# A change to a kernel

A Trainium2 kernel in Tile for eight cores. Each change is traced through the code before it is run; then its result is given, and at the end why.

## The reference

~~~python
import math
import jax, jax.numpy as jnp
from jax import lax
import numpy as np
D_MODEL = 1024
BATCH = 1
SEQ = 1024
DEPTH = 1
CHUNK = 64
D_MIX = D_MODEL
A_HEADS = 8
A_HEAD_DIM = 64
A_WIDTH = A_HEADS * A_HEAD_DIM
IDX_HEADS = 8
IDX_DIM = 32
TOPK_MAX = 256
B_HEADS = 4
B_KEY_DIM = 64
B_VAL_DIM = 128
B_WIDTH = B_HEADS * B_VAL_DIM
B_KEY_WIDTH = B_HEADS * B_KEY_DIM
GATE_RANK = 16
GATE_NORMALIZER = 16.0
N_BUCKETS = 32
MAX_DISTANCE = 128
D_FF = ((8 * D_MODEL + 3 * 256 - 1) // (3 * 256)) * 256
EPS = 1e-6
NEG = -1e30
SPLIT_SIZES = (
    A_WIDTH, A_WIDTH, A_WIDTH,
    IDX_HEADS * IDX_DIM, IDX_DIM, IDX_HEADS,
    B_KEY_WIDTH, B_KEY_WIDTH, B_WIDTH,
    GATE_RANK, B_WIDTH,
)
D_IN = sum(SPLIT_SIZES)
kernel_name = "hymba_dsa_gla_streaming_block"
def rmsnorm(x, g):
    xf = x.astype(jnp.float32)
    y = xf * lax.rsqrt(jnp.mean(xf * xf, axis=-1, keepdims=True) + EPS)
    return (y * g.astype(jnp.float32)).astype(x.dtype)
def t5_bucket(rel):
    half = N_BUCKETS // 2
    max_exact = half // 2
    ret = jnp.where(rel > 0, half, 0)
    n = jnp.abs(rel)
    nf = jnp.maximum(n, 1).astype(jnp.float32)
    large = max_exact + (jnp.log(nf / max_exact) / math.log(MAX_DISTANCE / max_exact)
                         * (half - max_exact)).astype(jnp.int32)
    large = jnp.minimum(large, half - 1)
    return ret + jnp.where(n < max_exact, n, large)
def dsa_mixer(q, k, v, q_idx, k_idx, w_idx, rel_bias):
    bsz, seq = q.shape[0], q.shape[1]
    topk = min(TOPK_MAX, seq // 4)
    n_blk = seq // CHUNK
    key_pos = jnp.arange(seq)
    k_idx_f = k_idx.astype(jnp.float32)
    def block(args):
        n, qb, qib, wb = args
        limit = (n + 1) * CHUNK
        qpos = n * CHUNK + jnp.arange(CHUNK)
        dots = jax.nn.relu(jnp.einsum('bqhd,bsd->bqhs', qib.astype(jnp.float32), k_idx_f)
                           * IDX_DIM ** -0.5)
        score = jnp.einsum('bqhs,bqh->bqs', dots, wb.astype(jnp.float32) * IDX_HEADS ** -0.5)
        score = jnp.where(key_pos[None, None, :] < limit, score, NEG)
        _, sel = lax.top_k(score, topk)
        valid = sel < limit
        kg = jax.vmap(lambda kb, ib: kb[ib])(k, sel)
        vg = jax.vmap(lambda vb, ib: vb[ib])(v, sel)
        bias = rel_bias[t5_bucket(sel - qpos[None, :, None])]
        logits = (jnp.einsum('bqhd,bqkhd->bqhk', qb, kg).astype(jnp.float32) * A_HEAD_DIM ** -0.5
                  + jnp.swapaxes(bias, 2, 3).astype(jnp.float32))
        logits = jnp.where(valid[:, :, None, :], logits, NEG)
        p = jax.nn.softmax(logits, axis=-1).astype(v.dtype)
        return jnp.einsum('bqhk,bqkhd->bqhd', p, vg)
    def to_blocks(t):
        return jnp.swapaxes(t.reshape(bsz, n_blk, CHUNK, *t.shape[2:]), 0, 1)
    out = lax.map(block, (jnp.arange(n_blk), to_blocks(q), to_blocks(q_idx), to_blocks(w_idx)))
    return jnp.swapaxes(out, 0, 1).reshape(bsz, seq, A_WIDTH)
def gla_mixer(q, k, v, log_a):
    bsz, seq, nh, dk = q.shape
    nc = seq // CHUNK
    def chunks(t):
        return t.astype(jnp.float32).reshape(bsz, nc, CHUNK, nh, -1).transpose(1, 0, 3, 2, 4)
    qc = chunks(q) * dk ** -0.5
    kc, vc, gc = chunks(k), chunks(v), chunks(log_a)
    bcum = jnp.cumsum(gc, axis=3)
    blast = bcum[..., -1:, :]
    q_in = qc * jnp.exp(bcum)
    k_in = kc * jnp.exp(-bcum)
    k_dec = kc * jnp.exp(blast - bcum)
    causal = jnp.tril(jnp.ones((CHUNK, CHUNK), dtype=bool))
    att = jnp.where(causal, jnp.einsum('nbhtd,nbhsd->nbhts', q_in, k_in), 0.0)
    o_intra = jnp.einsum('nbhts,nbhsv->nbhtv', att, vc)
    def step(state, inp):
        qi, kd, vv, bl = inp
        o = jnp.einsum('bhtd,bhdv->bhtv', qi, state)
        state = state * jnp.exp(bl)[:, :, 0, :, None] + jnp.einsum('bhsd,bhsv->bhdv', kd, vv)
        return state, o
    s0 = jnp.zeros((bsz, nh, dk, vc.shape[-1]), jnp.float32)
    _, o_inter = lax.scan(step, s0, (q_in, k_dec, vc, blast))
    o = o_intra + o_inter
    return o.transpose(1, 0, 3, 2, 4).reshape(bsz, seq, nh, -1)
def setup_float32(seed: int = 0) -> dict:
    key = jax.random.key(0)
    ks = jax.random.split(key, 16)
    f32 = jnp.float32
    nrm = lambda k, shape, s: jax.random.normal(k, shape, f32) * s
    return {
        "x": nrm(ks[0], (BATCH, SEQ, D_MODEL), 1.0),
        "norm_mix": 1.0 + nrm(ks[1], (DEPTH, D_MODEL), 0.02),
        "w_in": nrm(ks[2], (DEPTH, D_MODEL, D_IN), D_MODEL ** -0.5),
        "w_gate_up": nrm(ks[3], (DEPTH, GATE_RANK, B_KEY_WIDTH), GATE_RANK ** -0.5),
        "b_gate": nrm(ks[4], (DEPTH, B_KEY_WIDTH), 0.01),
        "gla_norm": 1.0 + nrm(ks[5], (DEPTH, B_WIDTH), 0.02),
        "w_out": nrm(ks[6], (DEPTH, D_MIX, D_MODEL), D_MIX ** -0.5),
        "rel_bias": nrm(ks[7], (N_BUCKETS, A_HEADS), 0.2),
        "norm_ffn": 1.0 + nrm(ks[8], (DEPTH, D_MODEL), 0.02),
        "w_ffn_gate": nrm(ks[9], (DEPTH, D_MODEL, D_FF), D_MODEL ** -0.5),
        "w_ffn_up": nrm(ks[10], (DEPTH, D_MODEL, D_FF), D_MODEL ** -0.5),
        "w_ffn_down": nrm(ks[11], (DEPTH, D_FF, D_MODEL), D_FF ** -0.5),
        "norm_final": 1.0 + nrm(ks[12], (D_MODEL,), 0.02),
    }
def reference_float32(x, norm_mix, w_in, w_gate_up, b_gate, gla_norm, w_out, rel_bias,
              norm_ffn, w_ffn_gate, w_ffn_up, w_ffn_down, norm_final):
    bsz, seq, _ = x.shape
    offsets = [int(o) for o in np.cumsum(SPLIT_SIZES)[:-1]]
    for l in range(DEPTH):
        h = rmsnorm(x, norm_mix[l])
        proj = h @ w_in[l]
        (qa, ka, va, qi, ki, wi, qb, kb, vb, gdown, ogate) = jnp.split(proj, offsets, axis=-1)
        o_a = dsa_mixer(qa.reshape(bsz, seq, A_HEADS, A_HEAD_DIM),
                        ka.reshape(bsz, seq, A_HEADS, A_HEAD_DIM),
                        va.reshape(bsz, seq, A_HEADS, A_HEAD_DIM),
                        qi.reshape(bsz, seq, IDX_HEADS, IDX_DIM), ki, wi, rel_bias)
        log_a = jax.nn.log_sigmoid((gdown @ w_gate_up[l] + b_gate[l]).astype(jnp.float32)) / GATE_NORMALIZER
        o_b = gla_mixer(qb.reshape(bsz, seq, B_HEADS, B_KEY_DIM),
                        kb.reshape(bsz, seq, B_HEADS, B_KEY_DIM),
                        vb.reshape(bsz, seq, B_HEADS, B_VAL_DIM),
                        log_a.reshape(bsz, seq, B_HEADS, B_KEY_DIM))
        o_b = rmsnorm(o_b, gla_norm[l].reshape(B_HEADS, B_VAL_DIM)).reshape(bsz, seq, B_WIDTH)
        o_b = (o_b * jax.nn.silu(ogate.astype(jnp.float32))).astype(x.dtype)
        mix = jnp.concatenate([o_a.astype(x.dtype), o_b], axis=-1) @ w_out[l]
        x = x + mix
        h = rmsnorm(x, norm_ffn[l])
        x = x + (jax.nn.silu(h @ w_ffn_gate[l]) * (h @ w_ffn_up[l])) @ w_ffn_down[l]
    return rmsnorm(x, norm_final)
_drawn_inputs = setup_float32
def setup_float32(seed=0):
    import zlib
    import numpy as np
    out = dict(_drawn_inputs(seed))
    spreads = {}
    factors = {'b_gate': 8.0, 'gla_norm': 6.463, 'rel_bias': 4.689, 'norm_ffn': 4.352, 'norm_final': 2.89}
    for name, (base, spread) in spreads.items():
        noise = np.random.default_rng([zlib.crc32(name.encode()), seed]).standard_normal(out[name].shape)
        drawn = base * np.exp(spread * noise) if base else spread * noise
        out[name] = __import__('jax').numpy.asarray(drawn.astype(out[name].dtype))
    for name, factor in factors.items():
        out[name] = (out[name] * factor).astype(out[name].dtype)
    return out
def setup_inputs():
    return {k: jnp.asarray(v).astype(jnp.bfloat16) for k, v in setup_float32(0).items()}
def reference(**inputs):
    out = reference_float32(**{k: v.astype(jnp.float32) for k, v in inputs.items()})
    return jax.tree.map(lambda v: v.astype(jnp.bfloat16), out)
~~~

## The kernel

This version passes the check below. Parts that the changes do not touch are left out, as marked.

~~~python
import math
from contextlib import ExitStack
import ml_dtypes
import numpy as np
import concourse.bass as bass
import concourse.tile as tile
from concourse import mybir
F32 = mybir.dt.float32
BF = mybir.dt.bfloat16
AF = mybir.ActivationFunctionType
ALU = mybir.AluOpType
AX = mybir.AxisListType
PSUM = bass.MemoryType.PSUM
NEG = -1e30
GROUP = [list(range(8))]
EPS = 1e-6
C_QA, C_KA, C_VA, C_QI, C_KI, C_WI, C_QB, C_KB, C_VB, C_GD, C_OG, C_END = (
    0, 512, 1024, 1536, 1792, 1824, 1832, 2088, 2344, 2856, 2872, 3384)
def input_shard_spec():
    return {"x": (None, ("core_a", "core_b", "hbm"), None)}
def _bucket(rel):
    n = np.abs(rel)
    nf = np.maximum(n, 1).astype(np.float32)
    large = 8 + (np.log(nf / np.float32(8)) / np.float32(math.log(16)) * np.float32(8)).astype(np.int32)
    return np.where(rel > 0, 16, 0) + np.where(n < 8, n, np.minimum(large, 15))
NR = 7
# ... lines 27 to 32 left out
    ident = np.concatenate([np.eye(128), np.eye(128)[::-1]], axis=1).astype(np.float32)
# ... lines 34 to 65 left out
def kernel(tc, ins, outs):
# ... lines 67 to 76 left out
    V, S, G, T, SP = nc.vector, nc.scalar, nc.gpsimd, nc.tensor, nc.sync
    with ExitStack() as es:
        pool = es.enter_context(tc.tile_pool(name="p", bufs=1))
        wk2 = es.enter_context(tc.tile_pool(name="wk2", bufs=2))
        big = es.enter_context(tc.tile_pool(name="big", bufs=1))
        psa = es.enter_context(tc.tile_pool(name="psa", bufs=2, space=PSUM))
        psb = es.enter_context(tc.tile_pool(name="psb", bufs=4, space=PSUM))
        dram = es.enter_context(tc.tile_pool(name="dr", bufs=1, space=bass.MemoryType.DRAM))
        E_ = mybir.EngineType
        es.enter_context(tc.manual_schedule(engines={E_.PE, E_.Activation, E_.DVE, E_.Pool, E_.SP}))
        def sb(shape, dt, name):
            return pool.tile(shape, dt, name=name)
        def pa(name="pa"):
            return psa.tile([128, 1024], F32, name=name, tag="pa")
        def pb(name="pb"):
            return psb.tile([128, 512], F32, name=name, tag="pb")
        def pt(name="pt"):
            return psb.tile([128, 512], F32, name=name, tag="pb")[:].bitcast(BF).rearrange("p (k r) -> p k r", k=8)
        done = []
        def after(later, earlier):
            tc.add_manual_dep(later.ins, earlier.ins.name, mybir.DependencyInfo(mybir.DependencyClass.Sync, mybir.DependencyReason.DATA), reason="load order")
# ... lines 98 to 103 left out
        def rt(reg, shape, dt, name, at=None):
            n = 1
            for d in shape[1:]:
                n *= d
            nbytes = (n * (4 if dt == F32 else 2) + 31) // 32 * 32
            if at is not None:
                return big.tile(shape, dt, name=name, offset=at)
            t_ = big.tile(shape, dt, name=name, offset=cur[reg])
            cur[reg] += nbytes
            assert cur[reg] <= lim[reg], (reg, name, cur[reg] - lim[reg])
            return t_
        def load(out, in_, lag=2):
            d_ = SP.dma_start(out=out, in_=in_)
            if len(done) >= lag:
                after(d_, done[-lag])
            done.append(d_)
            return d_
        def small(out, in_):
            return SP.dma_start(out=out, in_=in_)
        woff = [A0]
        def win(c0, c1, name):
            n = c1 - c0
            t_ = big.tile([128, 8, n], BF, name=name, offset=woff[0])
            woff[0] += (8 * n * 2 + 31) // 32 * 32
            return t_, w_in[0, :, c0:c1].rearrange("(k p) c -> p k c", p=128)
        wz = sb([128, 512], BF, "wz")
        V.memset(wz[:].bitcast(F32), 0.0)
        def keep_hot(n, dst, dep=None):
            for i in range(n):
                m_ = T.matmul(dst, lhsT=wz[:, 0:128], rhs=wz[:], start=True, stop=True)
                if dep is not None and i == 0:
                    after(m_, dep)
        hot0 = pb("hot0")
        keep_hot(9, hot0[:])
        warm = sb([1, 2], F32, "warm")
        V.memset(warm[:, 0:1], 1.0)
        S.activation(out=warm[:, 1:2], in_=warm[:, 0:1], func=AF.Exp)
        xt = sb([128, 1024], BF, "xt")
        small(xt[:], ins["x"][0, :, :])
        gbc = rt("B", [128, 1024], BF, "gbc")
        small(gbc[:], ins["norm_mix"][0, :].partition_broadcast(128))
        ident = sb([128, 128], BF, "ident")
        small(ident[:], id_d[:, 0:128])
        w_idx, src = win(C_QI, C_QB, "w_idx")
        small(w_idx[:], src)
        w_gd, src = win(C_GD, C_OG, "w_gd")
        small(w_gd[:], src)
        wgu = sb([16, 256], BF, "wgu")
        small(wgu[:], ins["w_gate_up"][0, :, :])
        bgt = sb([1, 256], BF, "bgt")
        small(bgt[:], ins["b_gate"][0:1, :])
        flt = sb([128, 88], F32, "flt")
        SP.dma_start(out=flt[:], in_=fl_d[bass.ds(pid, 1), :, :].rearrange("o p c -> (o p) c"))
        oht = rt("B", [32, 384], BF, "oht")
        small(oht[:], oh_d[:, :])
# ... lines 159 to 163 left out
        small(tiet[:], tie_d[:, :])
        vmt = sb([128, 1024], BF, "vmt")
        SP.dma_start(out=vmt[:], in_=vm_d[bass.ds(pid, 1), :, :].rearrange("o p c -> (o p) c"))
        cft = sb([128, 385], F32, "cft")
        small(cft[:], cf_d[:, :])
# ... lines 169 to 176 left out
        qz = rt("E", [128, 8, 128], BF, "qz")
        gz = rt("C", [128, 2, 4, 128], BF, "gz")
        epsn = sb([128, 2], F32, "epsn")
        V.memset(epsn[:, 0:1], -0.5)
        V.memset(epsn[:, 1:2], 0.5)
        onesf = sb([128, 128], F32, "onesf")
        V.memset(onesf[:], 1.0)
        ones2 = sb([2, 128], BF, "ones2")
        V.memset(ones2[:], 1.0)
        V.memset(kib[:, 0:7, :].bitcast(F32), 0.0)
        V.memset(qz[:].bitcast(F32), 0.0)
        G.memset(gz[:].bitcast(F32), 0.0)
        def rstd_of(ss, n, name):
            r_ = sb(list(ss.shape), F32, name + "_r")
            V.tensor_scalar(out=r_[:], in0=ss, scalar1=n * EPS, scalar2=None, op0=ALU.add)
            G.tensor_tensor(out=r_[:], in0=r_[:], in1=epsn[:, 0:1].to_broadcast(list(ss.shape)), op=ALU.pow)
            return r_
        def scaled_transpose(xg, r_, name, hT):
            dg = sb([128, 128], F32, name + "_dg")
            p1 = pt()
            for k in range(8):
                T.transpose(p1[:, k, :], xg[:, k * 128:(k + 1) * 128], ident[:])
            V.tensor_scalar(out=dg[:], in0=ident[:], scalar1=r_[:, 0:1], scalar2=32.0, op0=ALU.mult, op1=ALU.mult)
            prb = pb()
            T.matmul(prb[:, 0:128], lhsT=onesf[:], rhs=dg[:], start=True, stop=True)
            rb = sb([128, 128], F32, name + "_rb")
            S.copy(out=rb[:], in_=prb[:, 0:128])
            hot0 = pb("hot0")
            keep_hot(4, hot0[:])
            for q in range(4):
                V.tensor_tensor(out=hT[:, q * 2:q * 2 + 2, :], in0=p1[:, q * 2:q * 2 + 2, :], in1=rb[:].unsqueeze(1).to_broadcast([128, 2, 128]), op=ALU.mult)
        sq = rt("B", [128, 1024], BF, "sq")
        ss0 = sb([128, 1], F32, "ss0")
        S.activation(out=sq[:], in_=xt[:], func=AF.Square, accum_out=ss0[:])
        xg = rt("B", [128, 1024], BF, "xg")
        V.tensor_tensor(out=xg[:], in0=xt[:], in1=gbc[:], op=ALU.mult)
        r0 = rstd_of(ss0[:], 1024, "r0")
        hT = rt("B", [128, 8, 128], BF, "hT")
        scaled_transpose(xg, r0, "r0", hT)
        wki4 = rt("B", [128, 8, 128], BF, "wki4")
        for c in range(4):
            (G.tensor_copy if c % 2 else S.copy)(out=wki4[:, :, c * 32:(c + 1) * 32], in_=w_idx[:, :, 256:288])
        pk = pb()
        for k in range(8):
            T.matmul(pk[:, 0:128], lhsT=wki4[:, k, :], rhs=hT[:, k, :], start=(k == 0), stop=(k == 7))
        kis = rt("B", [128, 128], BF, "kis")
        S.copy(out=kis[:], in_=pk[:, 0:128])
        dmy = sb([128, 4], F32, "dmy")
        S.copy(out=dmy[:, 0:1], in_=kis[:, 0:1])
        S.copy(out=dmy[:, 1:2], in_=dmy[:, 0:1])
        gate2 = S.copy(out=dmy[:, 2:3], in_=dmy[:, 1:2])
        after(load(w_b[:, 4:8, :], src_b[:, 4:8, :]), gate2)
        w_vb, src = win(C_VB, C_GD, "w_vb")
        for kk in (0, 4):
            load(w_vb[:, kk:kk + 4, :], src[:, kk:kk + 4, :])
        with tc.collective(replica_groups=GROUP, shared_outs=[kib[:, 7:15, :]], sems=1) as cc:
            (rs,) = cc.sems
# ... lines 234 to 239 left out
            gd = sb([16, 128], BF, "gd")
            S.copy(out=gd[:], in_=pgd[0:16, 0:128])
            pn = pb()
            T.matmul(pn[0:8, 0:384], lhsT=rbt[:], rhs=oht[:], start=True, stop=True)
            nbs = sb([8, 384], BF, "nbs")
            S.copy(out=nbs[:], in_=pn[0:8, 0:384])
            pz = pb()
            T.matmul(pz[:, 0:256], lhsT=gd[:], rhs=wgu[:], start=True, stop=False)
            T.matmul(pz[:, 0:256], lhsT=ones2[0:1, :], rhs=bgt[:], start=False, stop=True)
            pq = pb()
            for t in range(2):
# ... lines 251 to 254 left out
            za = rt("B", [128, 256], F32, "za")
            S.activation(out=za[:], in_=pz[:, 0:256], func=AF.Abs)
            ze = rt("B", [128, 256], F32, "ze")
            S.activation(out=ze[:], in_=za[:], func=AF.Exp, scale=-1.0)
            zl = rt("B", [128, 256], F32, "zl")
            S.activation(out=zl[:], in_=ze[:], func=AF.Ln, bias=1.0)
            qT = rt("B", [128, 2, 128], BF, "qT")
            V.tensor_copy(out=qT[:], in_=pq[:, 0:256].rearrange("p (t r) -> p t r", t=2))
# ... lines 263 to 268 left out
            for h in range(8):
                V.tensor_scalar(out=dw[:, h, :], in0=ident[:], scalar1=wi[:, 0, h // 4, h % 4:h % 4 + 1], scalar2=None, op0=ALU.mult)
            nbd = dram.tile([8, 384], BF, name="nbd")
            SP.dma_start(out=nbd[:], in_=nbs[:])
            w_k, src = win(C_KA, C_VA, "w_k")
            for kk in (0, 4):
                load(w_k[:, kk:kk + 4, :], src[:, kk:kk + 4, :])
            nbv = nbd[:]
            skew = bass.AP(nbv.tensor, nbv.offset, [[1, 128], [384, 8], [1, 256]])
            SP.dma_start(out=nb[:], in_=skew)
            w_v, src = win(C_VA, C_QI, "w_v")
            for kk in (0, 4):
                load(w_v[:, kk:kk + 4, :], src[:, kk:kk + 4, :])
            w_q, src = win(C_QA, C_KA, "w_q")
            for kk in (0, 4):
                load(w_q[:, kk:kk + 4, :], src[:, kk:kk + 4, :])
# ... lines 285 to 293 left out
        V.tensor_copy(out=kwin[:], in_=kib[:, bass.ds(pid, 8), :])
        zm = rt("B", [128, 256], F32, "zm")
        V.tensor_scalar(out=zm[:], in0=pz[:, 0:256], scalar1=-1.0, scalar2=0.0, op0=ALU.mult, op1=ALU.max)
        sp = rt("B", [128, 256], F32, "sp")
        V.tensor_add(out=sp[:], in0=zm[:], in1=zl[:])
        S.activation(out=dmy[:, 3:4], in_=zl[:, 0:1], func=AF.Exp, scale=0.0)
# ... lines 300 to 328 left out
        def add_pair(u):
            for i in range(2):
                c, t, j = units[u + i]
                T.matmul(x_[c][:], lhsT=dw[:, 4 * t + j, :], rhs=rls[u + i][:], start=False, stop=(t == 1 and j == 3))
# ... lines 333 to 348 left out
        jv = rt("D", [128, 1024], BF, "jv", at=D1 + 8320)
        ja = rt("D", [128, 1024], BF, "ja", at=D1 + 10368)
        xs = rt("E", [128, 1024], F32, "xs")
        me = sb([128, 2], F32, "me")
        mm = sb([128, 2], F32, "mm")
        def stats(c):
            S.activation(out=ja[:, c * 512:(c + 1) * 512], in_=x_[c][:], func=AF.Square, accum_out=s12[:, 2 + c:3 + c])
        def to_sbuf(c):
            cs = slice(c * 512, (c + 1) * 512)
            V.tensor_tensor(out=xs[:, cs], in0=x_[c][:], in1=vmt[:, cs], op=ALU.add)
        stats(0)
        to_sbuf(0)
        V.tensor_tensor_reduce(out=rsw[:], in0=rsum[:], in1=wi[:].rearrange("p c t j -> p (c t j)"), op0=ALU.mult, op1=ALU.add, scale=1.0, scalar=0.0, accum_out=s12[:, 0:1])
# ... lines 362 to 364 left out
        wr = wrr[:, 0:NR + 1, :]
        ws = wrr[:, NR + 1:2 * NR + 1, :]
        wd = wrr[:, 2 * NR + 1:3 * NR + 1, :]
        tb = sb([128, 2], F32, "tb")
# ... lines 369 to 372 left out
        V.tensor_add(out=s12[:, 1:2], in0=s12[:, 2:3], in1=s12[:, 3:4])
        V.tensor_tensor(out=me[:], in0=s12[:, 0:2], in1=flt[:, 8:10], op=ALU.mult)
        V.scalar_tensor_tensor(out=sg_[:], in0=me[:, 0:1], scalar=me[:, 0:1], in1=me[:, 1:2], op0=ALU.mult, op1=ALU.subtract)
        V.tensor_scalar(out=sg_[:], in0=sg_[:], scalar1=-1.0, scalar2=0.0, op0=ALU.mult, op1=ALU.max)
        G.tensor_tensor(out=sg_[:], in0=sg_[:], in1=epsn[:, 1:2], op=ALU.pow)
        to_sbuf(1)
        V.tensor_scalar(out=mm[:], in0=flt[:, 16:18], scalar1=me[:, 0:1], scalar2=None, op0=ALU.mult)
        V.scalar_tensor_tensor(out=tb[:], in0=flt[:, 13:15], scalar=sg_[:, 0:1], in1=mm[:], op0=ALU.mult, op1=ALU.add)
        V.tensor_scalar(out=wrr[:].rearrange("p n c -> p (n c)"), in0=flt[:, 24:24 + 2 * (3 * NR + 1)], scalar1=sg_[:, 0:1], scalar2=None, op0=ALU.mult)
# ... lines 382 to 387 left out
        S.activation(out=ed[:], in_=pc[:, 0:256], func=AF.Exp)
        S.activation(out=dc[:], in_=pc[:, 768:770], func=AF.Exp)
        def proj(w, n, out):
            for k in range(8):
                T.matmul(out, lhsT=hT[:, k, :], rhs=w[:, k, 0:n], start=(k == 0), stop=(k == 7))
        def projT(w, out):
            for t in range(4):
                for k in range(8):
                    T.matmul(out[:, t * 128:(t + 1) * 128], lhsT=w[:, k, t * 128:(t + 1) * 128], rhs=hT[:, k, :], start=(k == 0), stop=(k == 7))
        def h_pre():
            S.activation(out=eb[:], in_=pc[:, 256:512], func=AF.Exp)
            G.tensor_copy(out=sts[:, 256:258], in_=dc[:])
            G.tensor_tensor(out=sts[:, 258:260], in0=dc[:], in1=sts[:, 256:258], op=ALU.subtract)
            st_["qk"], st_["vb"] = pb(), pb()
            proj(w_b, 512, st_["qk"][:])
            proj(w_vb, 512, st_["vb"][:])
        def h0():
            S.copy(out=kb[:], in_=st_["qk"][:, 256:512])
            S.mul(out=qb[:], in_=st_["qk"][:, 0:256], mul=0.125)
            G.tensor_tensor(out=kd[:], in0=kb[:], in1=ed[:], op=ALU.mult)
            G.tensor_tensor(out=g4[:, 0, :], in0=qb[:], in1=eb[:], op=ALU.mult)
        def h1():
            S.copy(out=vb[:], in_=st_["vb"][:])
            S.activation(out=ec[:], in_=pc[:, 512:768], func=AF.Exp)
            G.tensor_tensor(out=g4[:, 1, :], in0=qb[:], in1=ec[:], op=ALU.mult)
            pS = pb()
            st_["S"] = pS
            for h in range(4):
                T.matmul(pS[(h % 2) * 64:(h % 2) * 64 + 64, (h // 2) * 128:(h // 2) * 128 + 128], lhsT=kd[:, h * 64:(h + 1) * 64], rhs=vb[:, h * 128:(h + 1) * 128], start=True, stop=True)
            st_["k"] = pb()
            projT(w_k, st_["k"])
        def h2():
            S.copy(out=sts[:, 0:256], in_=st_["S"][:, 0:256])
            S.copy(out=ks[:], in_=st_["k"][:].rearrange("p (t r) -> p t r", t=4))
            st_["v"] = pb()
            proj(w_v, 512, st_["v"][:])
        def h3():
            S.copy(out=vs[:], in_=st_["v"][:])
            S.activation(out=en[:], in_=pc[:, 512:768], func=AF.Exp, scale=-1.0)
            G.tensor_tensor(out=g4[:, 2, :], in0=kb[:], in1=en[:], op=ALU.mult)
            st_["q"] = pb()
            projT(w_q, st_["q"])
        def q_half(half):
            S.mul(out=qz[:].rearrange("p (t e) r -> p t e r", e=2)[half * 64:(half + 1) * 64, :, half, :],
                  in_=st_["q"][half * 64:(half + 1) * 64, :].rearrange("p (t r) -> p t r", t=4), mul=0.125)
        def gz_half(e):
            S.copy(out=gz[:].rearrange("p a (t e) r -> p a t e r", e=2)[e * 64:e * 64 + 64, :, :, e, :],
                   in_=st_["p5"][e * 64:e * 64 + 64, 0:4, :].rearrange("p (a t) r -> p a t r", a=2))
        def h4():
            q_half(0)
            p5 = pt()
            st_["p5"] = p5
            for a in range(3):
                for t in range(2):
                    T.transpose(p5[:, a * 2 + t, :], g4[:, a, t * 128:(t + 1) * 128], ident[:])
            S.copy(out=gk[:], in_=p5[:, 4:6, :])
            st_["og"] = pb()
            proj(w_og, 512, st_["og"][:])
        def h5():
            q_half(1)
            gz_half(0)
        def h6():
            gz_half(1)
            st_["att"] = pb()
            for h in range(4):
                T.matmul(st_["att"][:, h * 128:(h + 1) * 128], lhsT=gk[:, h // 2, :], rhs=gz[:, 1, h, :], start=True, stop=True)
            S.copy(out=att0[:], in_=st_["att"][:].rearrange("p (h t) -> p h t", h=4))
        def h_end():
            S.activation(out=oe[:], in_=st_["og"][:], func=AF.Tanh, scale=0.5)
            S.copy(out=og[:], in_=st_["og"][:])
        st_ = {}
        qb = rt("B", [128, 256], F32, "qb")
# ... lines 460 to 471 left out
        str_ = rt("D", [128, 8, 260], BF, "str_", at=D1 + 4096)
        thr = sb([128, 1], F32, "thr")
        def probe(i):
            st_["probe"] = V.tensor_scalar(out=jv[:], in0=xs[:], scalar1=tb[:, 0:1], scalar2=None, op0=ALU.is_ge, op1=ALU.add, accum_out=cA[:])
            S.activation(out=ja[:], in_=xs[:], func=AF.Sign, bias=tb[:, 1:2], accum_out=cB[:])
        base = [sb([128, 2], F32, f"base{i}") for i in range(2)]
        def rounds(i, hook):
            probe(i)
            (G if i < 4 else V).tensor_tensor(out=base[i % 2][:], in0=tb[:], in1=wd[:, i, :], op=ALU.add)
            if hook:
                hook()
            if i >= 4:
                keep_hot(5, hot2[:, 0:512], st_["probe"])
            V.tensor_scalar(out=pa_[:], in0=cA[:], scalar1=255.5, scalar2=None, op0=ALU.is_ge)
            V.scalar_tensor_tensor(out=pb_[:], in0=cB[:], scalar=-512.5, in1=pa_[:], op0=ALU.is_ge, op1=ALU.add)
            V.scalar_tensor_tensor(out=tb[:], in0=ws[:, i, :], scalar=pb_[:, 0:1], in1=base[i % 2][:], op0=ALU.mult, op1=ALU.add)
        hot2 = pa("hot2")
        h_pre()
        KV = [kbuf[:, 7:15, :, :], vbuf[:, 7:15, :]]
# ... lines 491 to 496 left out
        with tc.collective(replica_groups=GROUP, shared_outs=KV + [str_[:]], sems=2) as cc:
            rs, rkv = cc.sems
            rounds(2, h2)
            inc_s = cc.remote_dma_broadcast_einops(str_[:], sts[:], remote_sem=rs, repeat="R p f -> S p R f")
            inc = cc.remote_dma_broadcast_einops(kbuf[:, 7:15, :, :].rearrange("p s t r -> p s (t r)"), ks[:].rearrange("p t r -> p (t r)"), remote_sem=rkv, repeat="R p f -> S p R f")
# ... lines 502 to 504 left out
            d0 = dm[:, 0, 0:7, :]
            G.tensor_scalar(out=d0, in0=str_[:, 1:8, 256:258], scalar1=-1.0, scalar2=None, op0=ALU.add)
            G.tensor_tensor(out=d0, in0=d0, in1=str_[:, 1:8, 258:260], op=ALU.add)
            G.tensor_tensor(out=d0, in0=d0, in1=flt[:, 1:8].unsqueeze(2).to_broadcast([128, 7, 2]), op=ALU.mult)
            G.tensor_scalar(out=d0, in0=d0, scalar1=1.0, scalar2=None, op0=ALU.add)
            G.tensor_tensor(out=dm[:, 1, 0:7, :], in0=dm[:, 0, 0:7, :], in1=dm[:, 0, 1:8, :], op=ALU.mult)
            G.tensor_tensor(out=dm[:, 2, 0:7, :], in0=dm[:, 1, 0:7, :], in1=dm[:, 1, 2:9, :], op=ALU.mult)
            G.tensor_tensor(out=dm[:, 0, 0:7, :], in0=dm[:, 2, 0:7, :], in1=dm[:, 2, 4:11, :], op=ALU.mult)
            G.tensor_tensor(out=cj[:], in0=dm[:, 0, 0:7, :], in1=flt[:, 0:7].unsqueeze(2).to_broadcast([128, 7, 2]), op=ALU.mult)
            G.tensor_tensor(out=dcj[:], in0=ident[:].unsqueeze(1).to_broadcast([128, 14, 128]), in1=cj[:].rearrange("p j t -> p (j t)").unsqueeze(2).to_broadcast([128, 14, 128]), op=ALU.mult)
            cc.wait_inc(rkv, inc, acquire=KV)
            rounds(4, h4)
            rounds(5, h5)
            rounds(6, h6)
        cur["A"] = A0
        w_o = rt("A", [128, 8, 1024], BF, "w_o")
        src = ins["w_out"][0, :, :].rearrange("(k p) c -> p k c", p=128)
        for kk in range(0, 8, 2):
            load(w_o[:, kk:kk + 2, :], src[:, kk:kk + 2, :])
        cnt = sb([128, 1], F32, "cnt")
        hi = sb([128, 1], F32, "hi")
        V.scalar_tensor_tensor(out=hi[:], in0=wr[:, NR, 0:1], scalar=3.5, in1=tb[:, 0:1], op0=ALU.mult, op1=ALU.add)
        st_["cnt"] = V.tensor_scalar(out=jv[:], in0=xs[:], scalar1=hi[:, 0:1], scalar2=None, op0=ALU.is_gt, op1=ALU.add, accum_out=cnt[:])
        h_end()
        oab = sb([128, 1024], BF, "oab")
        stb = sb([128, 2, 128], BF, "stb")
        oss = sb([128, 4], F32, "oss")
        obs = rt("D", [128, 512], F32, "obs", at=D1 + 12416)
        G.affine_select(out=att[:], in_=att0[:], pattern=[[0, 4], [1, 128]], base=0, channel_multiplier=-1, compare_op=ALU.is_ge, fill=0.0)
        G.tensor_tensor(out=og[:], in0=og[:], in1=glg[:], op=ALU.mult)
        G.tensor_scalar(out=oe[:], in0=oe[:], scalar1=0.5 * math.sqrt(128.0), scalar2=0.5 * math.sqrt(128.0), op0=ALU.mult, op1=ALU.add)
        G.tensor_tensor(out=og[:], in0=og[:], in1=oe[:], op=ALU.mult)
        def gla_state(pq_):
            for t in range(2):
                for j in range(7):
                    T.matmul(pq_[:, t * 128:(t + 1) * 128], lhsT=dcj[:, 2 * j + t, :], rhs=str_[:, j, t * 128:(t + 1) * 128], start=(j == 0), stop=(j == 6))
            S.copy(out=stb[:], in_=pq_[:, 0:256].rearrange("p (t v) -> p t v", t=2))
        def gla_out(pob):
            for h in range(4):
                T.matmul(pob[:, h * 128:(h + 1) * 128], lhsT=att[:, h, :], rhs=vb[:, h * 128:(h + 1) * 128], start=True, stop=False)
                T.matmul(pob[:, h * 128:(h + 1) * 128], lhsT=gz[:, 0, h, :], rhs=stb[:, h // 2, :], start=False, stop=True)
            S.copy(out=obs[:], in_=pob[:])
            for h in range(4):
                S.activation(out=ja[:, h * 128:(h + 1) * 128], in_=obs[:, h * 128:(h + 1) * 128], func=AF.Square, accum_out=oss[:, h:h + 1])
            G.tensor_tensor(out=og[:], in0=obs[:], in1=og[:], op=ALU.mult)
        def gla_norm():
            orr = rstd_of(oss[:], 128, "orr")
            G.tensor_tensor(out=oab[:, 512:1024].rearrange("p (h d) -> p h d", h=4), in0=og[:].rearrange("p (h d) -> p h d", h=4),
                            in1=orr[:].unsqueeze(2).to_broadcast([128, 4, 128]), op=ALU.mult)
        hot3 = pb("hot3")
        lgs, prs = [None] * 8, [None] * 8
        def logits(h):
            ps = pa()
            lgs[h] = ps
            for c in range(2):
                T.matmul(ps[:, c * 512:(c + 1) * 512], lhsT=qz[:, h, :], rhs=kbuf[:, bass.ds(pid + 4 * c, 4), h // 2, :], start=True, stop=(c == 0))
            T.matmul(ps[:, 768:1024], lhsT=flip_[:], rhs=nb[:, h, :], start=False, stop=True)
        logits(0)
        logits(1)
        keep_hot(3, hot3[:], st_["cnt"])
        gla_state(pb())
        gla_out(pb())
        gla_norm()
        t2 = rt("D", [128, 1024], F32, "t2", at=D1)
        V.scalar_tensor_tensor(out=t2[:], in0=jv[:], scalar=2.0 * NEG, in1=xs[:], op0=ALU.mult, op1=ALU.add)
        m8 = sb([128, 8], F32, "m8")
        ix = sb([128, 1], F32, "ix")
        V.tensor_scalar(out=ix[:], in0=cnt[:], scalar1=-1.0, scalar2=255.0, op0=ALU.mult, op1=ALU.add)
        V.tensor_scalar(out=ix[:], in0=ix[:], scalar1=0.0, scalar2=7.0, op0=ALU.max, op1=ALU.min)
        keep_hot(5, hot3[:], V.max(out=m8[:], in_=t2[:]))
        oh8 = sb([128, 8], F32, "oh8")
        V.scalar_tensor_tensor(out=oh8[:], in0=flt[:, 80:88], scalar=ix[:, 0:1], in1=m8[:], op0=ALU.is_equal, op1=ALU.mult)
        V.tensor_reduce(out=thr[:], in_=oh8[:], axis=AX.X, op=ALU.add)
        V.tensor_tensor(out=thr[:], in0=thr[:], in1=flt[:, 12:13], op=ALU.min)
        madd = rt("E", [128, 1024], BF, "madd")
        V.tensor_scalar(out=madd[:], in0=xs[:], scalar1=thr[:, 0:1], scalar2=NEG, op0=ALU.is_lt, op1=ALU.mult)
        den = sb([128, 8], F32, "den")
        rden = sb([128, 8], F32, "rden")
        mx = sb([128, 8], F32, "mx")
        oT = sb([128, 8, 128], BF, "oT")
        po, pm = pb("po"), [pb("pm"), pb("pm")]
        pp = pt()
        def masked_max(h):
            ps = lgs[h]
            V.tensor_tensor_reduce(out=ps[:], in0=ps[:], in1=madd[:], op0=ALU.add, op1=ALU.min, scale=-1.0, scalar=3e38, accum_out=mx[:, h:h + 1])
        def exps(h):
            prs[h] = rt("D", [128, 1024], BF, f"pr{h}", at=D1 + (h % 2) * 2048)
            S.activation(out=prs[h][:], in_=lgs[h][:], func=AF.Exp, bias=mx[:, h:h + 1], scale=-1.0, accum_out=den[:, h:h + 1])
        def flip_p(h):
            for s in range(8):
                T.transpose(pp[:, s, :], prs[h][:, s * 128:(s + 1) * 128], ident[:])
        def evac_p(h):
            prT = wk2.tile([128, 8, 128], BF, name="prT")
            if h == 7:
                S.copy(out=prT[:, 0:3, :], in_=pp[:, 0:3, :])
                V.tensor_copy(out=prT[:, 3:8, :], in_=pp[:, 3:8, :])
            else:
                V.tensor_copy(out=prT[:], in_=pp[:])
            return prT
        def weighted(h, prT):
            for s in range(8):
                T.matmul(po[:, h * 64:(h + 1) * 64], lhsT=prT[:, s, :], rhs=vbuf[:, bass.ds(pid + s, 1), h * 64:(h + 1) * 64], start=(s == 0), stop=(s == 7))
        def heads_out(h0, h1):
            V.reciprocal(out=rden[:, h0:h1], in_=den[:, h0:h1])
            V.tensor_tensor(out=oab[:, h0 * 64:h1 * 64].rearrange("p (h d) -> p h d", d=64), in0=po[:, h0 * 64:h1 * 64].rearrange("p (h d) -> p h d", d=64),
                            in1=rden[:, h0:h1].unsqueeze(2).to_broadcast([128, h1 - h0, 64]), op=ALU.mult)
        def out_proj(ks_, first, last):
            for i, k in enumerate(ks_):
                T.transpose(pp[:, i, :], oab[:, k * 128:(k + 1) * 128], ident[:])
            S.copy(out=oT[:, ks_[0]:ks_[-1] + 1, :], in_=pp[:, 0:len(ks_), :])
            for c in range(2):
                if first:
                    T.matmul(pm[c][:], lhsT=ident[:], rhs=xt[:, c * 512:(c + 1) * 512], start=True, stop=False)
                for k in ks_:
                    T.matmul(pm[c][:], lhsT=oT[:, k, :], rhs=w_o[:, k, c * 512:(c + 1) * 512], start=False, stop=(last and k == ks_[-1]))
        masked_max(0)
        masked_max(1)
        exps(0)
        prT = [None] * 8
        for h in range(8):
            if h < 7:
                exps(h + 1)
            if h < 6:
                logits(h + 2)
            flip_p(h)
            if h < 6:
                masked_max(h + 2)
            prT[h] = evac_p(h)
            if h > 0:
                weighted(h - 1, prT[h - 1])
            if h == 2:
                out_proj([4, 5], True, False)
            if h == 4:
                out_proj([6, 7], False, False)
        heads_out(0, 6)
        weighted(7, prT[7])
        out_proj([0, 1, 2], False, False)
        heads_out(6, 8)
        out_proj([3], False, True)
        keep_hot(2, po[:])
        cur["D"] = D1
        ss1 = sb([128, 2], F32, "ss1")
        x1 = rt("D", [128, 1024], F32, "x1")
        h2 = rt("D", [128, 1024], BF, "h2")
        h2T = rt("D", [128, 8, 128], BF, "h2T")
        for c in range(2):
            cs = slice(c * 512, (c + 1) * 512)
            S.activation(out=vmt[:, cs], in_=pm[c][:], func=AF.Square, accum_out=ss1[:, c:c + 1])
            V.tensor_tensor(out=h2[:, cs], in0=pm[c][:], in1=nfb[:, cs], op=ALU.mult)
            for k in range(4 * c, 4 * c + 4):
                T.transpose(pp[:, k, :], h2[:, k * 128:(k + 1) * 128], ident[:])
            V.tensor_copy(out=h2T[:, 4 * c:4 * c + 4, :], in_=pp[:, 4 * c:4 * c + 4, :])
            keep_hot(1, po[:])
        V.tensor_tensor(out=ss1[:, 0:1], in0=ss1[:, 0:1], in1=ss1[:, 1:2], op=ALU.add)
        r1 = rstd_of(ss1[:, 0:1], 1024, "r1")
        V.tensor_scalar(out=r1[:], in0=r1[:], scalar1=32.0, scalar2=None, op0=ALU.mult)
        S.activation(out=dmy[:, 3:4], in_=r1[:], func=AF.Silu)
        for c in range(2):
            V.tensor_copy(out=x1[:, c * 512:(c + 1) * 512], in_=pm[c][:])
        gut, wdt = [], []
        cur["B"] = B0
        cur["E"] = D0 + 19456
        for c in range(11):
            w_ = rt("A" if c < 4 else "B" if c < 10 else "E", [128, 8, 512], BF, f"gu{c}")
            load(w_[:, :, 0:256], ins["w_ffn_gate"][0, :, c * 256:(c + 1) * 256].rearrange("(k p) c -> p k c", p=128), lag=4)
            load(w_[:, :, 256:512], ins["w_ffn_up"][0, :, c * 256:(c + 1) * 256].rearrange("(k p) c -> p k c", p=128), lag=4)
            gut.append(w_)
        for c in range(11):
            d_ = big.tile([128, 2, 1024], BF, name=f"wd{c}", offset=C0 + c * 4096)
            load(d_[:], ins["w_ffn_down"][0, c * 256:(c + 1) * 256, :].rearrange("(k p) c -> p k c", p=128), lag=4)
            wdt.append(d_)
        aT = rt("D", [128, 22, 128], BF, "aT")
        acts = [None] * 11
        def flip(c):
            p8 = pt()
            for f in range(2):
                T.transpose(p8[:, f, :], acts[c][:, f * 128:(f + 1) * 128], ident[:])
            S.copy(out=aT[:, 2 * c:2 * c + 2, :], in_=p8[:, 0:2, :])
        for c in range(11):
            pg = pb()
            for k in range(8):
                T.matmul(pg[:], lhsT=h2T[:, k, :], rhs=gut[c][:, k, :], start=(k == 0), stop=(k == 7))
            if c:
                flip(c - 1)
            sg = wk2.tile([128, 256], F32, name="sg")
            S.activation(out=sg[:], in_=pg[:, 0:256], func=AF.Silu, scale=r1[:, 0:1])
            acts[c] = wk2.tile([128, 256], BF, name="act")
            V.scalar_tensor_tensor(out=acts[c][:], in0=pg[:, 256:512], scalar=r1[:, 0:1], in1=sg[:], op0=ALU.mult, op1=ALU.mult)
        flip(10)
        py = [pb("py"), pb("py")]
        for c in range(2):
            for f in range(22):
                T.matmul(py[c][:], lhsT=aT[:, f, :], rhs=wdt[f // 2][:, f % 2, c * 512:(c + 1) * 512], start=(f == 0), stop=(f == 21))
        cur["A"] = A0
        ya = rt("A", [128, 8, 1024], BF, "ya")
        x2 = rt("A", [128, 1024], F32, "x2")
        ym = rt("A", [128, 1024], BF, "ym")
        nlb = rt("A", [128, 1024], BF, "nlb")
        small(nlb[:], ins["norm_final"][:].partition_broadcast(128))
        ss2 = sb([128, 2], F32, "ss2")
        for c in range(2):
            cs = slice(c * 512, (c + 1) * 512)
            V.tensor_tensor(out=x2[:, cs], in0=py[c][:], in1=x1[:, cs], op=ALU.add)
            S.activation(out=vmt[:, cs], in_=x2[:, cs], func=AF.Square, accum_out=ss2[:, c:c + 1])
            V.tensor_tensor(out=x1[:, cs], in0=x2[:, cs], in1=nlb[:, cs], op=ALU.mult)
        V.tensor_tensor(out=ss2[:, 0:1], in0=ss2[:, 0:1], in1=ss2[:, 1:2], op=ALU.add)
        r2 = rstd_of(ss2[:, 0:1], 1024, "r2")
        r2b = sb([128, 1], F32, "r2b")
        S.mul(out=r2b[:], in_=r2[:], mul=32.0)
        V.tensor_scalar(out=ym[:, 0:640], in0=x1[:, 0:640], scalar1=r2[:, 0:1], scalar2=32.0, op0=ALU.mult, op1=ALU.mult)
        S.activation(out=ym[:, 640:1024], in_=x1[:, 640:1024], func=AF.Copy, scale=r2b[:, 0:1])
        with tc.collective(replica_groups=GROUP, shared_outs=[ya[:]], sems=1) as cc:
            (rs,) = cc.sems
# ... lines 718 to 721 left out
~~~

## The check

Each version is built for the chip and then run in the instruction-level simulator with its race detector on. The run must end, and the outputs must be finite and agree with the reference within bounds. A version can fail by a data race, a semaphore race, a deadlock, NaN or inf, wrong values, a read of memory that it has not written, or a refusal by the build. The simulator fills memory that was never written with NaN and refuses most reads of bytes that still belong to an earlier tile. Tile gives a tile its slot at its first write; tiles of one tag take their slots in the order in which the code first writes them, while other ready work may be reordered; a deadlock over slots is found when the kernel is built. The race detector takes semaphore waits and drains, with what follows from them, as order. Queue order serves between TensorE's matmuls and transposes, except in the row-tile case below; on another engine it does not order a compute instruction's write after an earlier compute instruction's read, whatever the distance. It also counts as data races, when nothing orders them, two engines on one PSUM bank and 32-partition quadrant, reads included; two matmuls from different row tiles of one tiling mode into one bank and quadrant; and two Pool instructions in which different Q7 cores both read or both write the same 16 partitions, the cores being counted from each operand's start partition. A wait on an engine's compute instruction covers its earlier compute instructions. Most reads of SBUF or PSUM bytes last written under another tensor's name are refused, padding included.

## Change 1, to the kernel above

~~~diff
--- before.py
+++ after.py
@@ -186,9 +186,9 @@
         V.memset(kib[:, 0:7, :].bitcast(F32), 0.0)
         V.memset(qz[:].bitcast(F32), 0.0)
         G.memset(gz[:].bitcast(F32), 0.0)
-        def rstd_of(ss, n, name):
+        def rstd_of(ss, n, name, eng=V):
             r_ = sb(list(ss.shape), F32, name + "_r")
-            V.tensor_scalar(out=r_[:], in0=ss, scalar1=n * EPS, scalar2=None, op0=ALU.add)
+            eng.tensor_scalar(out=r_[:], in0=ss, scalar1=n * EPS, scalar2=None, op0=ALU.add)
             G.tensor_tensor(out=r_[:], in0=r_[:], in1=epsn[:, 0:1].to_broadcast(list(ss.shape)), op=ALU.pow)
             return r_
         def scaled_transpose(xg, r_, name, hT):
@@ -522,9 +522,11 @@
         for kk in range(0, 8, 2):
             load(w_o[:, kk:kk + 2, :], src[:, kk:kk + 2, :])
         cnt = sb([128, 1], F32, "cnt")
-        hi = sb([128, 1], F32, "hi")
-        V.scalar_tensor_tensor(out=hi[:], in0=wr[:, NR, 0:1], scalar=3.5, in1=tb[:, 0:1], op0=ALU.mult, op1=ALU.add)
-        st_["cnt"] = V.tensor_scalar(out=jv[:], in0=xs[:], scalar1=hi[:, 0:1], scalar2=None, op0=ALU.is_gt, op1=ALU.add, accum_out=cnt[:])
+        hi = sb([128, 2], F32, "hi")
+        V.scalar_tensor_tensor(out=hi[:, 0:1], in0=wr[:, NR, 0:1], scalar=3.5, in1=tb[:, 0:1], op0=ALU.mult, op1=ALU.add)
+        V.tensor_scalar(out=hi[:, 1:2], in0=hi[:, 0:1], scalar1=-1.0, scalar2=None, op0=ALU.mult)
+        st_["cnt"] = V.tensor_scalar(out=jv[:], in0=xs[:], scalar1=hi[:, 0:1], scalar2=2.0 * NEG, op0=ALU.is_gt, op1=ALU.mult)
+        S.activation(out=ja[:], in_=xs[:], func=AF.Sign, bias=hi[:, 1:2], accum_out=cnt[:])
         h_end()
         oab = sb([128, 1024], BF, "oab")
         stb = sb([128, 2, 128], BF, "stb")
@@ -548,7 +550,7 @@
                 S.activation(out=ja[:, h * 128:(h + 1) * 128], in_=obs[:, h * 128:(h + 1) * 128], func=AF.Square, accum_out=oss[:, h:h + 1])
             G.tensor_tensor(out=og[:], in0=obs[:], in1=og[:], op=ALU.mult)
         def gla_norm():
-            orr = rstd_of(oss[:], 128, "orr")
+            orr = rstd_of(oss[:], 128, "orr", G)
             G.tensor_tensor(out=oab[:, 512:1024].rearrange("p (h d) -> p h d", h=4), in0=og[:].rearrange("p (h d) -> p h d", h=4),
                             in1=orr[:].unsqueeze(2).to_broadcast([128, 4, 128]), op=ALU.mult)
         hot3 = pb("hot3")
@@ -564,24 +566,22 @@
         keep_hot(3, hot3[:], st_["cnt"])
         gla_state(pb())
         gla_out(pb())
-        gla_norm()
         t2 = rt("D", [128, 1024], F32, "t2", at=D1)
-        V.scalar_tensor_tensor(out=t2[:], in0=jv[:], scalar=2.0 * NEG, in1=xs[:], op0=ALU.mult, op1=ALU.add)
+        V.tensor_tensor(out=t2[:], in0=jv[:], in1=xs[:], op=ALU.add)
         m8 = sb([128, 8], F32, "m8")
         ix = sb([128, 1], F32, "ix")
-        V.tensor_scalar(out=ix[:], in0=cnt[:], scalar1=-1.0, scalar2=255.0, op0=ALU.mult, op1=ALU.add)
+        V.tensor_scalar(out=ix[:], in0=cnt[:], scalar1=-0.5, scalar2=-257.0, op0=ALU.mult, op1=ALU.add)
         V.tensor_scalar(out=ix[:], in0=ix[:], scalar1=0.0, scalar2=7.0, op0=ALU.max, op1=ALU.min)
+        oh8 = sb([128, 8], F32, "oh8")
+        V.tensor_scalar(out=oh8[:], in0=flt[:, 80:88], scalar1=ix[:, 0:1], scalar2=4.0 * NEG, op0=ALU.is_lt, op1=ALU.mult)
         keep_hot(5, hot3[:], V.max(out=m8[:], in_=t2[:]))
-        oh8 = sb([128, 8], F32, "oh8")
-        V.scalar_tensor_tensor(out=oh8[:], in0=flt[:, 80:88], scalar=ix[:, 0:1], in1=m8[:], op0=ALU.is_equal, op1=ALU.mult)
-        V.tensor_reduce(out=thr[:], in_=oh8[:], axis=AX.X, op=ALU.add)
-        V.tensor_tensor(out=thr[:], in0=thr[:], in1=flt[:, 12:13], op=ALU.min)
+        V.tensor_tensor_reduce(out=oh8[:], in0=oh8[:], in1=m8[:], op0=ALU.add, op1=ALU.max, scale=1.0, scalar=4.0 * NEG, accum_out=thr[:])
+        V.tensor_scalar(out=thr[:], in0=thr[:], scalar1=-1e29, scalar2=flt[:, 12:13], op0=ALU.max, op1=ALU.min)
         madd = rt("E", [128, 1024], BF, "madd")
         V.tensor_scalar(out=madd[:], in0=xs[:], scalar1=thr[:, 0:1], scalar2=NEG, op0=ALU.is_lt, op1=ALU.mult)
         den = sb([128, 8], F32, "den")
         rden = sb([128, 8], F32, "rden")
         mx = sb([128, 8], F32, "mx")
-        oT = sb([128, 8, 128], BF, "oT")
         po, pm = pb("po"), [pb("pm"), pb("pm")]
         pp = pt()
         def masked_max(h):
@@ -590,16 +590,15 @@
         def exps(h):
             prs[h] = rt("D", [128, 1024], BF, f"pr{h}", at=D1 + (h % 2) * 2048)
             S.activation(out=prs[h][:], in_=lgs[h][:], func=AF.Exp, bias=mx[:, h:h + 1], scale=-1.0, accum_out=den[:, h:h + 1])
+        pps = [pp] * 8
         def flip_p(h):
+            if h == 7:
+                pps[7] = pa()[:].bitcast(BF).rearrange("p (k r) -> p k r", k=16)[:, 0:8, :]
             for s in range(8):
-                T.transpose(pp[:, s, :], prs[h][:, s * 128:(s + 1) * 128], ident[:])
+                T.transpose(pps[h][:, s, :], prs[h][:, s * 128:(s + 1) * 128], ident[:])
         def evac_p(h):
             prT = wk2.tile([128, 8, 128], BF, name="prT")
-            if h == 7:
-                S.copy(out=prT[:, 0:3, :], in_=pp[:, 0:3, :])
-                V.tensor_copy(out=prT[:, 3:8, :], in_=pp[:, 3:8, :])
-            else:
-                V.tensor_copy(out=prT[:], in_=pp[:])
+            V.tensor_copy(out=prT[:], in_=pps[h][:])
             return prT
         def weighted(h, prT):
             for s in range(8):
@@ -608,15 +607,23 @@
             V.reciprocal(out=rden[:, h0:h1], in_=den[:, h0:h1])
             V.tensor_tensor(out=oab[:, h0 * 64:h1 * 64].rearrange("p (h d) -> p h d", d=64), in0=po[:, h0 * 64:h1 * 64].rearrange("p (h d) -> p h d", d=64),
                             in1=rden[:, h0:h1].unsqueeze(2).to_broadcast([128, h1 - h0, 64]), op=ALU.mult)
-        def out_proj(ks_, first, last):
+        def o_flip(ks_, dst):
             for i, k in enumerate(ks_):
-                T.transpose(pp[:, i, :], oab[:, k * 128:(k + 1) * 128], ident[:])
-            S.copy(out=oT[:, ks_[0]:ks_[-1] + 1, :], in_=pp[:, 0:len(ks_), :])
+                T.transpose(dst[:, i, :], oab[:, k * 128:(k + 1) * 128], ident[:])
+        oTs = [None] * 8
+        def o_evac(ks_, src):
+            t_ = sb([128, len(ks_), 128], BF, f"oT{ks_[0]}")
+            S.copy(out=t_[:], in_=src[:, 0:len(ks_), :])
+            for i, k in enumerate(ks_):
+                oTs[k] = t_[:, i, :]
+        def x_in():
             for c in range(2):
-                if first:
-                    T.matmul(pm[c][:], lhsT=ident[:], rhs=xt[:, c * 512:(c + 1) * 512], start=True, stop=False)
+                T.matmul(pm[c][:], lhsT=ident[:], rhs=xt[:, c * 512:(c + 1) * 512], start=True, stop=False)
+        def o_mm(ks_, last=False):
+            for c in range(2):
                 for k in ks_:
-                    T.matmul(pm[c][:], lhsT=oT[:, k, :], rhs=w_o[:, k, c * 512:(c + 1) * 512], start=False, stop=(last and k == ks_[-1]))
+                    T.matmul(pm[c][:], lhsT=oTs[k], rhs=w_o[:, k, c * 512:(c + 1) * 512], start=False, stop=(last and k == ks_[-1]))
+        pm1t = pm[1][:].bitcast(BF).rearrange("p (k r) -> p k r", k=8)
         masked_max(0)
         masked_max(1)
         exps(0)
@@ -624,37 +631,57 @@
         for h in range(8):
             if h < 7:
                 exps(h + 1)
+            if h == 3:
+                o_evac([4, 5, 6, 7], pm1t)
             if h < 6:
                 logits(h + 2)
             flip_p(h)
             if h < 6:
                 masked_max(h + 2)
+            if h == 7:
+                heads_out(0, 6)
+                o_flip([0, 1, 2], pp)
             prT[h] = evac_p(h)
-            if h > 0:
+            if h == 7:
+                o_evac([0, 1, 2], pp)
+            if h > 0 :
                 weighted(h - 1, prT[h - 1])
             if h == 2:
-                out_proj([4, 5], True, False)
-            if h == 4:
-                out_proj([6, 7], False, False)
-        heads_out(0, 6)
+                o_flip([4, 5, 6, 7], pm1t)
+            if h == 3:
+                x_in()
+            if 4 <= h < 6:
+                o_mm([h])
+            if h == 6:
+                o_mm([6, 7])
         weighted(7, prT[7])
-        out_proj([0, 1, 2], False, False)
+        o_mm([0, 1, 2])
         heads_out(6, 8)
-        out_proj([3], False, True)
-        keep_hot(2, po[:])
+        o_flip([3], pp)
+        keep_hot(1, po[:])
+        o_evac([3], pp)
+        o_mm([3], True)
         cur["D"] = D1
         ss1 = sb([128, 2], F32, "ss1")
         x1 = rt("D", [128, 1024], F32, "x1")
         h2 = rt("D", [128, 1024], BF, "h2")
-        h2T = rt("D", [128, 8, 128], BF, "h2T")
-        for c in range(2):
+        h2T = [rt("D", [128, 4, 128], BF, f"h2T{c}") for c in range(2)]
+        pph = [pp, pa()[:].bitcast(BF).rearrange("p (k r) -> p k r", k=16)]
+        def square(c):
+            S.activation(out=vmt[:, c * 512:(c + 1) * 512], in_=pm[c][:], func=AF.Square, accum_out=ss1[:, c:c + 1])
+        def scale_flip(c):
             cs = slice(c * 512, (c + 1) * 512)
-            S.activation(out=vmt[:, cs], in_=pm[c][:], func=AF.Square, accum_out=ss1[:, c:c + 1])
             V.tensor_tensor(out=h2[:, cs], in0=pm[c][:], in1=nfb[:, cs], op=ALU.mult)
-            for k in range(4 * c, 4 * c + 4):
-                T.transpose(pp[:, k, :], h2[:, k * 128:(k + 1) * 128], ident[:])
-            V.tensor_copy(out=h2T[:, 4 * c:4 * c + 4, :], in_=pp[:, 4 * c:4 * c + 4, :])
-            keep_hot(1, po[:])
+            for k in range(4):
+                T.transpose(pph[c][:, k, :], h2[:, (4 * c + k) * 128:(4 * c + k + 1) * 128], ident[:])
+        keep_hot(3, po[:])
+        scale_flip(0)
+        square(1)
+        S.copy(out=h2T[0][:], in_=pph[0][:, 0:4, :])
+        keep_hot(1, po[:])
+        scale_flip(1)
+        square(0)
+        V.tensor_copy(out=h2T[1][:], in_=pph[1][:, 0:4, :])
         V.tensor_tensor(out=ss1[:, 0:1], in0=ss1[:, 0:1], in1=ss1[:, 1:2], op=ALU.add)
         r1 = rstd_of(ss1[:, 0:1], 1024, "r1")
         V.tensor_scalar(out=r1[:], in0=r1[:], scalar1=32.0, scalar2=None, op0=ALU.mult)
@@ -683,17 +710,18 @@
         for c in range(11):
             pg = pb()
             for k in range(8):
-                T.matmul(pg[:], lhsT=h2T[:, k, :], rhs=gut[c][:, k, :], start=(k == 0), stop=(k == 7))
+                T.matmul(pg[:], lhsT=h2T[k // 4][:, k % 4, :], rhs=gut[c][:, k, :], start=(k == 0), stop=(k == 7))
             if c:
                 flip(c - 1)
             sg = wk2.tile([128, 256], F32, name="sg")
             S.activation(out=sg[:], in_=pg[:, 0:256], func=AF.Silu, scale=r1[:, 0:1])
             acts[c] = wk2.tile([128, 256], BF, name="act")
             V.scalar_tensor_tensor(out=acts[c][:], in0=pg[:, 256:512], scalar=r1[:, 0:1], in1=sg[:], op0=ALU.mult, op1=ALU.mult)
-        flip(10)
         py = [pb("py"), pb("py")]
         for c in range(2):
             for f in range(22):
+                if c == 0 and f == 10:
+                    flip(10)
                 T.matmul(py[c][:], lhsT=aT[:, f, :], rhs=wdt[f // 2][:, f % 2, c * 512:(c + 1) * 512], start=(f == 0), stop=(f == 21))
         cur["A"] = A0
         ya = rt("A", [128, 8, 1024], BF, "ya")
~~~

### Trace

1. Hunks in order.
 - `rstd_of` gains `eng=V`, which picks the engine of the `n * EPS` add on `r_`.
 - `hi` becomes [128, 2] with its negation in column 1. `jv` now holds 0 or 2·NEG, and `cnt` comes from a ScalarE Sign accumulation into `ja`.
 - `gla_norm` passes `G` to `rstd_of`.
 - The call `gla_norm()` goes. `t2`, `ix`, `oh8`, `thr` are recomputed, and the shared `oT` goes.
 - Head 7's probabilities are transposed into a new "pa" tile, `pps[7]`.
 - `out_proj` splits into `o_flip`, `o_evac`, `x_in`, `o_mm`. Blocks 4 to 7 pass through `pm1t`, a BF view of `pm[1]`.
 - The loop order changes. `h2T` splits into two tiles, and `pph[1]` is another "pa" tile.
 - The FFN uses `h2T[k // 4]`, and `flip(10)` moves inside the down projection.

2. `eng=V` is bound when `def` runs, after `V` was assigned, so calls without the argument are unchanged. With `G` the operands `oss` and `r_` are SBUF fp32 tiles, which GpSimd may touch. Both Pool instructions in `rstd_of` cover the same 128 partitions from start 0, and Tile places the wait from the add to the pow. This place closes.

3. Does the Sign sum give the right index? With c values above `hi` and none equal, the sum is c − (1024 − c) = 2c − 1024. Then −0.5·sum − 257 = 512 − c − 257 = 255 − c, the old formula exactly. The bias is `hi[:, 1:2]` = −`hi`, written by VectorE before use. A value equal to `hi` would shift the count by one half, which does not break the arithmetic in general. `jv` = −2e30 where the test holds, so `t2` = `jv` + `xs` is the old expression.

4. Does the new `thr` select the same entry? The old code multiplied `flt[:, 80:88] == ix` with `m8`; that equality only makes sense if the columns hold 0 to 7 (the table contents are left out). For ix = 3, `oh8` is −4e30 in columns 0 to 2 and 0 in 3 to 7. Adding `m8`, sorted downwards, and taking the maximum leaves `m8[3]`. The clamp at −1e29 and the minimum with `flt[:, 12:13]` follow. `oh8` is allocated before its first write. The selection holds.

5. PSUM next. Does "pa" with bufs=2 block on `pps[7]`? `logits(0)` to `logits(7)` alternate the two slots; the new tile at h = 7 takes the slot of `lgs[6]`, last read by `exps(6)`, issued at h = 5. `pph[1]` then takes the slot of `lgs[7]`, last read by `exps(7)` at h = 6. Neither reader depends on the new tile, so no slot cycle arises. Each view has 8 blocks of 128 BF elements, 2048 bytes, one bank.

6. At h = 7, `o_flip([0, 1, 2], pp)` writes `pp` while `evac_p(7)` reads `pps[7]`, a different bank. The earlier reader of `pp` is the VectorE copy of h = 6, on which Tile makes the transposes wait. `o_evac([0, 1, 2], pp)` reads after the transposes.

7. `pm1t`: transposes at h = 2 fill bytes 0 to 1023 of `pm[1]`'s bank. `o_evac([4, 5, 6, 7], pm1t)` at h = 3 copies them, then `x_in()` at h = 3 starts the group with `start=True`, clearing the bits and overwriting. The Trainium skill says that a first matmul clears the bank's written bits and then overwrites, so the transposed residue does not enter the sum. `o_mm([4])`, `o_mm([5])`, `o_mm([6, 7])`, `o_mm([0, 1, 2])` and `o_mm([3], True)` cover all eight blocks once.

8. Who writes the source of step 7? `o_flip([4, 5, 6, 7], pm1t)` reads `oab[:, k * 128:(k + 1) * 128]` for k = 4 to 7, thus columns 512 to 1023. Printed writers of `oab`: `heads_out(h0, h1)` writes `oab[:, h0 * 64:h1 * 64]`; (0, 6) covers columns 0 to 383 and (6, 8) covers 384 to 511. The other writer is inside `gla_norm`: `G.tensor_tensor(out=oab[:, 512:1024]...)`.

9. Is `gla_norm` called anywhere? The diff turns `gla_out(pb())` / `gla_norm()` / `t2 = ...` into `gla_out(pb())` / `t2 = ...`. `gla_out` ends with the product into `og` and calls nothing. Reading the loop at h = 0, 1, 2, the hooks there are `exps`, `logits`, `flip_p`, `masked_max`, `evac_p`, `weighted` and then `o_flip`; none reaches `gla_norm`. The added-line count of hunk `@@ -564,24 +566,22 @@` comes to 22 as stated, and that of the loop hunk to 57, so no call is hidden between the printed lines. The remaining omitted lines lie before the definition of `oab` or in the final collective, after this read.

10. At h = 2, therefore, the four transposes read columns 512 to 1023 of `oab` with no earlier writer. The tile has not had any write at that point: the first `heads_out` is at h = 7. No memset covers it and `oab` is a fresh `sb` name. The read is of memory never written, on every schedule. Were it let through, NaN would go through the transposes into `pm1t`.

11. The tail, briefly. `h2T[c]` are [128, 4, 128] tiles, indexed `[k // 4][:, k % 4, :]`, and together take the bytes of the old tile. `square(0)` and `square(1)` fill both columns of `ss1` before the add. `flip(10)` writes `aT` blocks 20 and 21 at f = 10 of c = 0, before f = 20 reads them; its `pt()` takes a "pb" slot after `py[0]`'s first write, and the older `pg` and `p8` readers do not wait on `py`. This closes.

12. Weighing: the arithmetic, the banks and the slot orders close. The lost call to `gla_norm` is certain and comes first, at the h = 2 transposes, before any NaN could be seen in an output. The forecast is a refused read of the unwritten half of `oab`; NaN further on is the second possibility.

Verdict before the run: it reads memory that it has not written, or goes out of bounds (chance of passing: 3 in 100).

### Result

The version produced NaN or inf.

~~~text
concourse.bass_interp.WorkerFailure: Worker process crashed during simulation: 1 (exit code 1), 2 (exit code 1), 3 (exit code 1), 4 (exit code 1), 5 (exit code 1), 6 (exit code 1), 7 (exit code 1), 8 (exit code 1)
Worker 1 raised bass_rust.NonfiniteError: pm_795 has 65536 nan elements, 100%
(The other workers' errors are in this exception's `raised`, and on stderr.)
~~~

## Trying a fix

Steps 9 and 10 found this fault. `pm_795` is one of the `pm` tiles: 128 × 512 = 65536 elements, all NaN from `oab` columns 512 to 1023, by way of `oTs[4]` to `oTs[7]`. The run reports the NaN, not a refused read. The lost `gla_norm()` call must return.

~~~diff
--- before.py
+++ after.py
@@ -567,4 +567,5 @@
         gla_state(pb())
         gla_out(pb())
+        gla_norm()
         t2 = rt("D", [128, 1024], F32, "t2", at=D1)
         V.tensor_tensor(out=t2[:], in0=jv[:], in1=xs[:], op=ALU.add)
~~~

The call after `gla_out(pb())` has `oss` and `og` ready and writes `oab[:, 512:1024]` before the transposes at h = 2. Its work is all on Pool over partitions from 0, and it adds only the small tile `orr_r`, which the parent version also held. The first fault may hide one in the later code, such as `pm1t`, the new "pa" tiles or the moved `flip(10)`; their recounts close, so a pass is likely. Chance of passing: 88 in 100.

The patched version passed the check.

The pass confirms that the restored call was the missing step; the patched version was not run on a chip. It cures the fault and gives up no other part of the change. The call could also stand later, before h = 2. The try's "by way of `oTs[4]` to `oTs[7]`" is not shown: 65536 also fits the 128 × 4 × 128 BF elements that `o_evac([4, 5, 6, 7], pm1t)` reads earlier. The other hunks were not tested alone.

## Why change 1 failed

The deciding rule comes from the check: memory never written holds NaN; here a transpose carried it on. The missing writer comes from the code. Before the change, `gla_norm()` stood after `gla_out(pb())` and filled these columns ahead of every transpose of them.

On a chip the kernel would be harmed too: blocks 4 to 7 would be whatever bytes lay in `oab`, and the normalised GLA output would never enter `pm`. This follows from the code and was not run.

The trace in hindsight. The cause was found, but the predicted first failure was not: steps 8 to 10 found the missing writer, while step 12 forecast "a refused read of the unwritten half of `oab`". In fact the read of `oab` was not refused; the run reported NaN in `pm`, which step 12 ranked second.

Step 9 is false in "The added-line count of hunk ... comes to 22" and in 57 for the loop hunk: those are new-side totals; 6 and 35 lines are added. Its conclusion stands. Step 5 is false in "Each view has 8 blocks ... one bank": `pph[1]` has 16 over two banks, of which 4 in one bank are used. Step 3 is not exact in "`t2` = `jv` + `xs` is the old expression": `jv` is a BF tile, so it now holds 2·NEG rounded to BF, where the old code multiplied by 2·NEG in the instruction. The marked entries still lie near −2e30.

The patched version keeps the sums, slots and banks of steps 2 to 7 and 11, so its pass settles those doubts for the simulator. Step 4 rested on left-out table contents.

To carry over. When a change replaces a block and moves its consumers, look for a surviving call of each helper defined nearby, and for each column range read check that some remaining line writes it first.
